# A change to a kernel

A Trainium2 kernel in raw Bass. Each change is traced through the code before it is run; then its result is given, and at the end why.

## The inputs

From the reference program:

~~~python
D_MODEL = 1024
BATCH = 1
SEQ = 2048
DEPTH = 1
EPS = 1e-6
HEAD_DIM = 64
GLA_HEADS = 4
GLA_DK = 48
GLA_DV = 96
GLA_WIDTH = GLA_HEADS * GLA_DV
GLA_GATE_RANK = 16
GLA_GATE_TEMP = 16.0
GLA_CHUNK = 64
LRU_WIDTH = 256
LRU_BLOCKS = 8
LRU_BLOCK = LRU_WIDTH // LRU_BLOCKS
LRU_C = 8.0
LRU_CONV = 4
SWA_HEADS = 6
SWA_WIDTH = SWA_HEADS * HEAD_DIM
DILATED_PATTERNS = ((128, 1), (512, 4), (2048, 16))
SWA_BLOCK = 128
ROPE_THETA = 500000.0
ROPE_DIM = HEAD_DIM // 4
MIX_WIDTH = GLA_WIDTH + LRU_WIDTH + SWA_WIDTH
FFN_DIM = 2816
FFN_CONV = 3
IN_SPLITS = (GLA_HEADS * GLA_DK, GLA_HEADS * GLA_DK, GLA_WIDTH, GLA_WIDTH, GLA_GATE_RANK,
             LRU_WIDTH, LRU_WIDTH, SWA_WIDTH, SWA_WIDTH, SWA_WIDTH)
IN_COLS = sum(IN_SPLITS)
kernel_name = 'hymba_style_gla_rglru_dilated_swa_trunk'
_drawn_inputs = setup_inputs
def setup_inputs(seed: int = 0) -> dict:
    key = jax.random.key(seed)
    ks = jax.random.split(key, 22)
    a0 = jax.random.uniform(ks[12], (DEPTH, LRU_WIDTH), jnp.float32, minval=0.9, maxval=0.999)
    a_base = a0 ** (1.0 / LRU_C)
    lru_lambda = jnp.log(a_base) - jnp.log1p(-a_base)
    return {
        'x': jax.random.normal(ks[0], (BATCH, SEQ, D_MODEL), jnp.float32),
        'norm_mix': _gain(ks[1], (DEPTH, D_MODEL)),
        'w_in': _normal(ks[2], (DEPTH, D_MODEL, IN_COLS), D_MODEL ** -0.5),
        'gla_w_gate': _normal(ks[3], (DEPTH, GLA_GATE_RANK, GLA_HEADS * GLA_DK), GLA_GATE_RANK ** -0.5),
        'gla_b_gate': _normal(ks[4], (DEPTH, GLA_HEADS * GLA_DK), 0.1),
        'gla_norm': _gain(ks[5], (DEPTH, GLA_DV)),
        'lru_conv_w': _normal(ks[6], (DEPTH, LRU_CONV, LRU_WIDTH), LRU_CONV ** -0.5),
        'lru_conv_b': _normal(ks[7], (DEPTH, LRU_WIDTH), 0.02),
        'lru_w_a': _normal(ks[8], (DEPTH, LRU_BLOCKS, LRU_BLOCK, LRU_BLOCK), LRU_BLOCK ** -0.5),
        'lru_b_a': _normal(ks[9], (DEPTH, LRU_WIDTH), 0.1),
        'lru_w_x': _normal(ks[10], (DEPTH, LRU_BLOCKS, LRU_BLOCK, LRU_BLOCK), LRU_BLOCK ** -0.5),
        'lru_b_x': _normal(ks[11], (DEPTH, LRU_WIDTH), 0.1),
        'lru_lambda': lru_lambda,
        'lru_norm': _gain(ks[13], (DEPTH, LRU_WIDTH)),
        'swa_norm': _gain(ks[14], (DEPTH, SWA_WIDTH)),
        'w_out': _normal(ks[15], (DEPTH, MIX_WIDTH, D_MODEL), MIX_WIDTH ** -0.5),
        'norm_ffn': _gain(ks[16], (DEPTH, D_MODEL)),
        'ffn_w_up': _normal(ks[17], (DEPTH, D_MODEL, 2 * FFN_DIM), D_MODEL ** -0.5),
        'ffn_conv_w': _normal(ks[18], (DEPTH, FFN_CONV, 2 * FFN_DIM), FFN_CONV ** -0.5),
        'ffn_conv_b': _normal(ks[19], (DEPTH, 2 * FFN_DIM), 0.02),
        'ffn_w_down': _normal(ks[20], (DEPTH, FFN_DIM, D_MODEL), FFN_DIM ** -0.5),
        'norm_final': _gain(ks[21], (D_MODEL,)),
    }
def setup_inputs(seed=0):
    import zlib
    import numpy as np
    out = dict(_drawn_inputs(seed))
    spreads = {}
    factors = {'gla_b_gate': 4.209, 'lru_b_a': 5.98, 'lru_b_x': 4.622, 'ffn_conv_b': 4.633}
    for name, (base, spread) in spreads.items():
        noise = np.random.default_rng([zlib.crc32(name.encode()), seed]).standard_normal(out[name].shape)
        drawn = base * np.exp(spread * noise) if base else spread * noise
        out[name] = __import__('jax').numpy.asarray(drawn.astype(out[name].dtype))
    for name, factor in factors.items():
        out[name] = (out[name] * factor).astype(out[name].dtype)
    return out
~~~

## The kernel

This version passes the check below. Parts that the changes do not touch are left out, as marked.

~~~python
from contextlib import ExitStack
import numpy as np
import concourse.bass as bass
from concourse import mybir
F32 = mybir.dt.float32
F32R = mybir.dt.float32r
BF16 = mybir.dt.bfloat16
ALU = mybir.AluOpType
ACT = mybir.ActivationFunctionType
AX = mybir.AxisListType
P = 128
D = 1024
KT = D // P
S = 2048
NB = 512
BLOCKS = S // NB
# ... lines 17 to 20 left out
GH = 4
# ... lines 22 to 24 left out
CH = 128
# ... lines 26 to 40 left out
STAGED_AT = FRONT_ORIGIN - 12288
X_RING = 3
QK_FIRST = FRONT_ORIGIN + 45088
ATTENTION_CONSTS = FRONT_ORIGIN + 61056
MASKED = 188416
LARGEST = float(np.finfo(np.float32).max)
HD = 64
# ... lines 48 to 51 left out
def product(pe, out, w_hi, w_lo, x_hi, x_lo, steps, x_ready=None, ready_before=0):
    n = len(w_hi)
    for k in steps:
# ... lines 55 to 58 left out
        last = pe.matmul(out, w_lo[k], x_hi[k], start=False, stop=(k == n - 1))
    return last
def three_passes(pe, out, w_hi, w_lo, x_hi, x_lo, first, last, resumed=False):
    pe.matmul(out, w_hi, x_hi, start=first, stop=False, skip_group_check=resumed)
    pe.matmul(out, w_hi, x_lo, start=False, stop=False, skip_group_check=resumed)
    return pe.matmul(out, w_lo, x_hi, start=False, stop=last, skip_group_check=resumed)
def mixer_front(nc, x_t, norm_gain, w_tiles, rope, proj_t, gate_w, gate_b, chunk_starts, causal, ident, gla_gain, lr_consts, lr_gate_w, mix_t,
                stored, first_in, qk_first, idb, ident_bf, mask, masks):
    with ExitStack() as ctx:
# ... lines 68 to 79 left out
        staged = nc.alloc_sbuf_tensor_at("ip_staged", [P, 2, NB], F32, offset=STAGED_AT)
# ... lines 81 to 108 left out
        scores = placed("gl_scores", [P, GH, CH], 25088)
# ... lines 110 to 211 left out
        scores_ready = sem("gl_scores_ready")
# ... lines 213 to 228 left out
        def blk(b):
            return slice(b * NB, (b + 1) * NB)
# ... lines 231 to 249 left out
        def _(sp):
# ... lines 251 to 268 left out
            def store(n):
# ... lines 270 to 272 left out
                elif is_rope(n):
# ... lines 274 to 276 left out
                sp.dma_start(proj_t[t][:, blk(b)], staged[:, n % 2, :]).then_inc(stored[n % 2], 16)
# ... lines 278 to 313 left out
            def gl_load_low(j):
                at = slice(j * CH, (j + 1) * CH)
# ... lines 316 to 319 left out
            def gl_load_qkv(j):
                at = slice(j * CH, (j + 1) * CH)
# ... lines 322 to 327 left out
            def gl_load_r(j):
                at = slice(j * CH, (j + 1) * CH)
# ... lines 330 to 338 left out
            def load_first_of_attention():
# ... lines 340 to 342 left out
                sp.dma_start(idb[:, :], ident_bf).then_inc(first_in, 16)
                sp.dma_start(mask[:, :, :], masks).then_inc(first_in, 16)
                for a, t in ((0, T_CQ), (1, T_CK)):
                    sp.dma_start(qk_first[:, a, :, :], proj_t[t:t + GROUPS, :, blk(0)].rearrange("g p s -> p g s")).then_inc(first_in, 16)
# ... lines 347 to 390 left out
        def _(pool):
            pool.wait_ge(gain_in, 16)
            def scale_weights(t):
# ... lines 394 to 398 left out
                pool.tensor_tensor(at, at, gain[:, :].unsqueeze(2).to_broadcast([P, KT, P]),
# ... lines 400 to 404 left out
            def rotate(n):
# ... lines 406 to 410 left out
                pool.tensor_tensor(staged[:, n % 2, :], staged[:, n % 2, :], tables[:, n % 2, 0, :], ALU.mult).then_inc(rp_cos, 1)
# ... lines 412 to 432 left out
        def _(act):
# ... lines 434 to 457 left out
            def curve(n):
                act.wait_ge(bank_free, 8 + n + 1)
                at = staged[:, n % 2, :]
# ... lines 461 to 614 left out
        def _(dve):
# ... lines 616 to 643 left out
            def drain(n):
                dve.wait_ge(product_done, n + 1)
                dve.wait_ge(stored[n % 2], 16 * (n // 2 + 1))
                at, bank, scale = staged[:, n % 2, :], banks[bank_of(n)][:, :], rstd[:, blk(place(n)[1])]
                if T_CQ <= place(n)[0] < T_CK:
                    dve.scalar_tensor_tensor(out=at, in0=bank, scalar=HD ** -0.5, in1=scale, op0=ALU.mult, op1=ALU.mult).then_inc(bank_free, 1)
                else:
                    dve.tensor_tensor(at, bank, scale, ALU.mult).then_inc(bank_free, 1)
            def turn_pairs(n):
# ... lines 653 to 655 left out
                elif ropes_up_to(n) == 1:
                    dve.wait_ge(lr_out_ready, LT * BLOCKS)
                dve.stream_shuffle(turned_pair[:, n % 2, :], staged[:, n % 2, :], ROTATE).then_inc(rp_turned, 1)
            def add_rotated(n):
                dve.wait_ge(rp_sin, ropes_up_to(n))
                dve.wait_ge(rp_cos, ropes_up_to(n))
                at = staged[:, n % 2, :]
# ... lines 663 to 709 left out
            def gl_zero():
                dve.memset(scores[:, :, :], 0.0).then_inc(gl_zeroed, 1)
# ... lines 712 to 716 left out
            def gl_decays(j):
# ... lines 718 to 727 left out
                mid = halves(cum[:, :, :])[:, :, 31:32].to_broadcast([P, 2 * GP, 64])
# ... lines 729 to 734 left out
                end = cum[:, :, CH - 1:CH].to_broadcast([P, GP, CH])
                dve.tensor_tensor(k_end[:, j % 2, :, :], end, cum[:, :, :], ALU.subtract).then_inc(ends_ready, 1)
                border = cum[:, :, 63:64].to_broadcast([P, GP, 64])
# ... lines 738 to 761 left out
            def gl_mask(j):
# ... lines 763 to 765 left out
                for b in range(2):
                    sc = scores[:, :, :].rearrange("p (m b) i -> p m b i", b=2)[:, :, b, :]
# ... lines 768 to 770 left out
                ins.then_inc(scores_ready, 1)
# ... lines 772 to 786 left out
            def gl_scale_outputs(j):
# ... lines 788 to 790 left out
                dve.tensor_tensor(o_n[:, :].rearrange("p (h v) -> p h v", v=DV), o_all[:, j % 4, :].rearrange("p (h v) -> p h v", v=DV),
                                  gl_rstd[:, j % 4, :].unsqueeze(2).to_broadcast([P, GH, DV]), ALU.mult).then_inc(o_n_ready, 1)
# ... lines 793 to 857 left out
        def _(pe):
# ... lines 859 to 875 left out
            def project(n, first, last):
                t, b = place(n)
                p = t % 2
                ins = product(pe, banks[bank_of(n)][:, :],
                              [w_hi[:, p, k, :] for k in range(KT)], [w_lo[:, p, k, :] for k in range(KT)],
                              [x_hi[:, k, blk(b)] for k in range(KT)], [x_lo[:, k, blk(b)] for k in range(KT)],
                              range(first, last), x_ready if n < FIRST and t == 0 else None, KT * b)
                if last == KT:
# ... lines 884 to 929 left out
            def gl_inner(j):
# ... lines 931 to 933 left out
                for h in range(GH):
                    m, b = h // 2, h % 2
                    rows = slice(64 * b, 64 * b + DK)
# ... lines 937 to 953 left out
            def gl_output(j, h):
                if h == 0:
                    pe.wait_ge(scores_ready, j + 1)
# ... lines 957 to 960 left out
                pe.matmul(out, scores[:, h, :], v_tok[:, h * DV:(h + 1) * DV], start=True, stop=False)
# ... lines 962 to 1006 left out
HEADS = 6
GROUPS = HEADS // 2
DILATIONS = (1, 4, 16)
SPAN = 128
TILES_0 = S // SPAN
DOUBLE = 8
FIRST_1 = TILES_0 + DOUBLE
TURNS = FIRST_1 + TILES_0
OW = HD + 1
ROW = HEADS * (OW + 1)
NEG = HEADS * OW
CW = HEADS * HD
# ... lines 1019 to 1021 left out
def attention_blocks():
# ... lines 1023 to 1027 left out
    for b in range(S // (DILATIONS[1] * SPAN)):
        for r in range(DILATIONS[1]):
            yield 1, r, b
def dilated_attention(nc, proj_t, ident, swa_gain, v_scratch, o_scratch, mix_t, w_down, s_t,
                      proj_stored, first_in, qk_first, idb, mask, w_slabs, w_loaded, w_first_loaded, mix_loaded, out_stored, w_raw, mix_in, w_first, mix_fifth, mix_even_hi):
    with ExitStack() as ctx:
# ... lines 1034 to 1040 left out
        qkv = sb("qkv", [P, 3, GROUPS, S])
        idf = sb("idf", [P, P])
        gain = sb("gain", [P, GROUPS])
        eps = sb("eps", [P, 1])
        q_s = sb("q_s", [P, 2, GROUPS, 2 * SPAN])
        k_s = sb("k_s", [P, 2, GROUPS, 2 * SPAN])
        v_tok = sb("v_tok", [P, V_RING, HEADS, OW])
        probs = sb("probs", [P, GROUPS, 4 * SPAN])
        probs_t = sb("probs_t", [P, GROUPS, 4 * SPAN])
# ... lines 1050 to 1058 left out
        out = sb("out", [P, 2, GROUPS, NB])
        w_sums = sb("w_sums", [P, W_RING, 4, OC * P])
        masked = nc.alloc_sbuf_tensor_at("at_masked", [P, GROUPS, 2, 2 * SPAN], F32, offset=MASKED)
        def bank(name, n=1):
            return ctx.enter_context(nc.psum_tensor("at_" + name, [P, n * NB], F32))
        s_pair = [bank(f"s{i}", 2)[:, :].rearrange("p (h k) -> p h k", h=2) for i in range(2)]
# ... lines 1065 to 1073 left out
        qk_in = [sem(f"qk_in{b}") for b in range(BLOCKS)]
        values_in = [sem(f"values_in{b}") for b in range(BLOCKS)]
        cleared = sem("cleared")
        q_staged = sem("q_staged")
        staged = sem("staged")
        scores_ready = sem("scores_ready")
        max_ready = sem("max_ready")
        probs_ready = sem("probs_ready")
# ... lines 1082 to 1109 left out
        def blk(b):
            return slice(b * NB, (b + 1) * NB)
        def double(j):
            return TILES_0 <= j < FIRST_1
        def tokens(a, j):
            pat, r, b = blocks[j]
            at = qkv[:, a, :, :]
            if pat == 2:
                return at.rearrange("p g (i c q) -> p g q c i", c=4, q=4)[:, :, r, 2 * b:2 * b + 2, :]
            dil = DILATIONS[pat]
            first = dil * SPAN * b + r
            return at[:, :, first:first + dil * (SPAN - 1) + 1:dil]
        def tokens_before(a, j):
            pat, r, b = blocks[j]
            dil = DILATIONS[pat]
            first = dil * SPAN * max(b - 1, 0) + r
            return qkv[:, a, :, first:first + dil * (SPAN - 1) + 1:dil]
        def rows_of(scratch, j):
            pat, r, b = blocks[j]
            if pat == 2:
                return scratch.rearrange("(i c q) w -> q i c w", c=4, q=4)[r, :, 2 * b:2 * b + 2, :]
            dil = DILATIONS[pat]
            first = dil * SPAN * b + r
            return scratch[first:first + dil * (SPAN - 1) + 1:dil, :].unsqueeze(1)
        def v_slot(j):
            return 2 * (j - TILES_0) % V_RING if double(j) else j % V_RING
        def v_half(j, half):
            pat, r, b = blocks[j]
            if pat == 2:
                return v_slot(j) + half
            if b == 0:
                return v_slot(j) if half == 0 else (v_slot(j) + V_RING - 1 if pat == 0 else v_slot(j) + 4) % V_RING
            return v_slot(j) if half else (j - (1 if pat == 0 else 4)) % V_RING
        def v_known(engine, j):
            if j < TILES_0:
                engine.wait_ge(v_ready, j + 1)
            elif double(j):
                engine.wait_ge(v_in[v_slot(j)], 16 * ((j - TILES_0) // 4 + 1))
            else:
                engine.wait_ge(v_in[v_slot(j)], 16 * ((j - FIRST_1) // V_RING + 1 + (2 if v_slot(j) % 2 == 0 else 0)))
# ... lines 1150 to 1156 stand in the diff
            return weight[:, i % 2, which, 0:parts(i), :].unsqueeze(3).to_broadcast([P, parts(i), HEADS, OW])
        def sums_at(i):
            return o_sb[:, i % 2, 0:parts(i), 0:NEG]
        def rows_at(i):
            return rows[:, (i - TILES_0) % R_RING, 0:parts(i), 0:NEG]
        @block.sync
        def _(sp):
            def load_one(b, a, t, landed):
                sp.dma_start(qkv[:, a, :, blk(b)], proj_t[t:t + GROUPS, :, blk(b)].rearrange("g p s -> p g s")).then_inc(landed[b], 16)
            def store_sums(i):
                if i < TILES_0:
                    sp.wait_ge(o_taken, i + 1)
                    sp.wait_ge(neg_saved, i + 1)
                else:
                    sp.wait_ge(joined, i - TILES_0 + 1)
                sp.dma_start(rows_of(o_scratch[0 if i < TILES_0 else 1], i), o_sb[:, i % 2, 0:parts(i), :]).then_inc(stored[i % 2], 16)
            def store_values(b):
                sp.wait_ge(v_ready, b + 1)
                sp.dma_start(v_scratch[b * SPAN:(b + 1) * SPAN, :], v_tok[:, v_slot(b), :, :].rearrange("p h d -> p (h d)")).then_inc(v_stored, 16)
            def load_values(j):
                if j == TILES_0:
                    sp.wait_ge(v_stored, 16 * TILES_0)
                if double(j):
                    sp.wait_ge(o_done, min(TILES_0, 8 + 2 * (j - TILES_0) + 3) if j < TILES_0 + 4 else j - 4 + 1)
                elif j < FIRST_1 + V_RING:
                    sp.wait_ge(o_done, FIRST_1 - 4 + v_slot(j) // 2 + 1)
                else:
                    sp.wait_ge(o_done, j - 4 + 1)
                at = v_slot(j)
                sp.dma_start(v_tok[:, at:at + parts(j), :, :].rearrange("p c h d -> p c (h d)"), rows_of(v_scratch, j)).then_inc(v_in[at], 16)
            def load_rows(j):
                m = j - TILES_0
                if j < FIRST_1:
# ... lines 1190 to 1197 left out
                sp.dma_start(rows[:, m % R_RING, 0:parts(j), :], rows_of(o_scratch[0 if j < FIRST_1 else 1], j)).then_inc(rows_in[m % R_RING], 16)
# ... lines 1199 to 1224 left out
            for b in range(BLOCKS):
                load_one(b, 0, T_CQ, qk_in)
                load_one(b, 1, T_CK, qk_in)
                if b:
                    load_one(b, 2, T_CV, values_in)
            for j in range(TURNS):
# ... lines 1231 to 1245 left out
                if TILES_0 <= j and j + 2 < TURNS:
                    load_values(j + 2)
                if TILES_0 <= j - 2 < FIRST_1:
                    store_sums(j - 2)
                if TILES_0 <= j and j + 2 < TURNS:
                    load_rows(j + 2)
                if j >= FIRST_1 + 8 and (j - FIRST_1) % 4 == 0:
                    store_out((j - FIRST_1) // 4 - 2)
                if j + 3 == TURNS:
# ... lines 1255 to 1257 left out
            for p in range(2):
                sp.wait_ge(stored[p], 16 * FIRST_1 // 2)
        @block.gpsimd
        def _(pool):
            def stage(j):
                if j >= TILES_0 + 2:
                    pool.wait_ge(scores_ready, GROUPS * (j - 1))
                elif j == TILES_0:
                    for b in range(BLOCKS):
                        pool.wait_ge(qk_in[b], 32)
                if double(j):
                    for c in range(2):
                        pool.tensor_copy(k_s[:, j % 2, :, c * SPAN:(c + 1) * SPAN], tokens(1, j)[:, :, c, :]).then_inc(staged, 1)
                else:
                    pool.tensor_copy(k_s[:, j % 2, :, 0:SPAN], tokens_before(1, j)).then_inc(staged, 1)
                    pool.tensor_copy(k_s[:, j % 2, :, SPAN:2 * SPAN], tokens(1, j)).then_inc(staged, 1)
                    pool.tensor_copy(q_s[:, j % 2, :, 0:SPAN], tokens(0, j)).then_inc(staged, 1)
            def log_weights(i):
                m = i - TILES_0
                n = parts(i)
# ... lines 1278 to 1291 left out
            def make_diagonal(i):
                f = i - FIRST_1
                if f == 0:
                    pool.wait_ge(consts_in, 16)
                pool.wait_ge(rstd_ready, f + 1)
                if f >= 2:
                    pool.wait_ge(turned_out, f - 1)
                pool.tensor_scalar(diagonal[:, i % 2, :], idf[:, :], ss[:, i % 2, :], None, ALU.mult).then_inc(diagonal_ready, 1)
            def sum_weights(i):
                pool.wait_ge(neg_saved, i + 3)
                pool.wait_ge(w_in[i % W_RING], 32 * (i // W_RING + 1))
                at = w_sums[:, i % W_RING, :, :]
                pool.tensor_tensor(at[:, 3, :], at[:, 2, :], at[:, 3, :], ALU.add).then_inc(w_summed, 1)
                pool.wait_ge(w_summed, 4 * i + 1)
                pool.tensor_tensor(at[:, 2, :], at[:, 0, :], at[:, 2, :], ALU.subtract).then_inc(w_summed, 1)
                pool.wait_ge(w_summed, 4 * i + 2)
                pool.tensor_tensor(at[:, 0, :], at[:, 3, :], at[:, 0, :], ALU.subtract).then_inc(w_summed, 1)
                pool.wait_ge(w_summed, 4 * i + 3)
                pool.tensor_tensor(at[:, 1, :], at[:, 1, :], at[:, 0, :], ALU.subtract).then_inc(w_summed, 1)
            pool.memset(v_tok[:, :, :, :], 1.0).then_inc(ones_set, 1)
            for i in range(KP):
                sum_weights(i)
            for j in range(TILES_0 - 1, TURNS + 4):
                if j + 1 < FIRST_1:
                    stage(j + 1)
                if TILES_0 <= j - 2 < TURNS:
                    weigh(j - 2)
                    join(j - 2)
                if FIRST_1 <= j - 3 < TURNS:
                    make_diagonal(j - 3)
                if FIRST_1 <= j + 1 < TURNS:
                    stage(j + 1)
                if TILES_0 <= j - 1 < TURNS:
                    log_weights(j - 1)
        def staged_after(j):
            return 2 * (j - TILES_0 + 1) if double(j) else 2 * DOUBLE + 3 * (j - FIRST_1 + 1)
        @block.scalar
        def _(act):
            def exps(j, g):
                act.wait_ge(max_ready, GROUPS * j + (g + 1))
                if j:
                    act.wait_ge(pt_done, GROUPS * j + (g - 2))
                n = 2 * SPAN // parts(j)
                for hh in range(2):
                    for c in range(parts(j)):
                        at = slice(2 * SPAN * hh + n * c, 2 * SPAN * hh + n * (c + 1))
                        negated = j >= FIRST_1
                        ins = act.activation(probs[:, g, at], (masked[:, g] if negated else scores_at(j, g))[:, hh, n * c:n * (c + 1)], ACT.Exp,
                                             bias=neg[:, j % 2, c, 2 * g + hh:2 * g + hh + 1], scale=-1.0 if negated else 1.0)
                ins.then_inc(probs_ready, 1)
            def turned_odd(i):
                act.wait_ge(pt_done, GROUPS * i + 2)
                if i:
                    act.wait_ge(o_done, i)
                act.activation(probs_t[:, 1, :], t_bank[(i + 1) % 2][:, :], ACT.Copy).then_inc(pt_odd, 1)
            def take_values(b):
                act.wait_ge(vt_done, b + 1)
                if b == 0:
                    act.wait_ge(ones_set, 1)
                if b >= V_RING:
                    act.wait_ge(o_done, b - V_RING + 2)
                    act.wait_ge(v_stored, 16 * (b - V_RING + 1))
                act.activation(v_tok[:, v_slot(b), :, 0:HD], v_bank[:, 0:CW].rearrange("p (h d) -> p h d", h=HEADS), ACT.Copy).then_inc(v_ready, 1)
            def stage_queries(j):
                if j == TILES_0:
                    for b in range(BLOCKS):
                        act.wait_ge(qk_in[b], 32)
                if j >= TILES_0 + 2:
                    act.wait_ge(scores_ready, GROUPS * (j - 1))
                act.activation(q_s[:, j % 2, :, :].rearrange("p g (c i) -> p g c i", c=2), tokens(0, j), ACT.Copy).then_inc(q_staged, 1)
            def weights(i):
                act.wait_ge(apart, 2 * (i - TILES_0 + 1))
                at = weight[:, i % 2, :, 0:parts(i), :]
                act.activation(at, at, ACT.Exp).then_inc(weight_ready, 1)
            def norm(i):
                f = i - FIRST_1
                act.wait_ge(o_f_ready, f + 1)
                if f >= 2:
                    act.wait_ge(diagonal_ready, f - 1)
                if f:
                    act.wait_ge(squared, f)
                act.activation(squares[:, :], o_f[:, i % 2, :], ACT.Square, accum_out=ss[:, i % 2, :]).then_inc(squared, 1)
                act.wait_ge(squared, f + 1)
                act.activation(ss[:, i % 2, :], ss[:, i % 2, :], ACT.Ln, bias=eps[:, :], scale=1.0 / CW).then_inc(ln_ready, 1)
                act.wait_ge(ln_ready, f + 1)
                act.activation(ss[:, i % 2, :], ss[:, i % 2, :], ACT.Exp, scale=-0.5).then_inc(rstd_ready, 1)
            act.preload_act_table_set("natural_log_exp_and_others")
            act.wait_ge(cleared, 1)
            for j in range(TURNS + 5):
                if j < TURNS:
                    exps(j, 0)
                if j < FIRST_1:
                    exps(j, 1)
                if 0 <= j - 1 < TURNS:
                    turned_odd(j - 1)
                if FIRST_1 <= j < TURNS:
                    exps(j, 1)
                if j < TURNS:
                    exps(j, 2)
                if TILES_0 <= j - 1 < TURNS:
                    weights(j - 1)
                if j < TILES_0:
                    take_values(j)
                if TILES_0 <= j + 2 < FIRST_1:
                    stage_queries(j + 2)
                if FIRST_1 <= j - 2 < TURNS:
                    norm(j - 2)
                if j == TURNS:
                    act.wait_ge(w_first_loaded, 16)
                    act.activation(w_first[:, 0, :, :], w_raw[:, 0, :, 0:P], ACT.Copy).then_inc(first_hi_ready, 1)
                if j == TURNS + 1:
                    for k in range(4):
                        act.wait_ge(mix_loaded[k], 16)
                        act.activation(mix_even_hi[:, k, :], mix_in[:, k, :], ACT.Copy)
        @block.vector
        def _(dve):
            dve.memset(eps[:, :], EPS).then_inc(cleared, 1)
            def maxima(j, g):
                dve.wait_ge(scores_ready, GROUPS * j + (g + 1))
                if g == 0 and 2 <= j < TILES_0 + 2:
                    dve.wait_ge(neg_saved, j - 1)
                elif g == 0 and j >= 2:
                    dve.wait_ge(apart, 2 * (j - 1 - TILES_0))
                at = scores_at(j, g)
                if double(j):
                    dve.tensor_reduce(neg[:, j % 2, :, 2 * g:2 * g + 2].rearrange("p c h -> p h c"), at.rearrange("p h (c k) -> p h c k", c=2),
                                      AX.X, ALU.max, negate=True).then_inc(max_ready, 1)
                elif j < FIRST_1:
                    dve.tensor_reduce(neg[:, j % 2, 0, 2 * g:2 * g + 2], at, AX.X, ALU.max, negate=True).then_inc(max_ready, 1)
                else:
                    dve.wait_ge(probs_ready, GROUPS * (j - 1) + g + 1)
                    for hh in range(2):
                        ins = dve.tensor_tensor_reduce(masked[:, g, hh, :], at[:, hh, :], mask[:, 1 if blocks[j][2] else 0, :], -1.0, LARGEST,
                                                       ALU.add, ALU.min, neg[:, j % 2, 0, 2 * g + hh:2 * g + hh + 1])
                    ins.then_inc(max_ready, 1)
            def turned_even(i, g):
                dve.wait_ge(pt_done, GROUPS * i + (g + 1))
                if i:
                    dve.wait_ge(o_done, i)
                dve.tensor_copy(probs_t[:, g, :], t_bank[(i + g) % 2][:, :]).then_inc(pt_even, 1)
            def find_low(i):
                m, n = i - TILES_0, parts(i)
                dve.wait_ge(rows_in[m % R_RING], 16 * (m // R_RING + 1))
                dve.wait_ge(max_ready, GROUPS * (i + 1))
                dve.wait_ge(stored[i % 2], 16 * (min(i, FIRST_1) // 2))
                if m >= 2:
                    dve.wait_ge(apart, 2 * (m - 1))
                dve.tensor_tensor(o_sb[:, i % 2, 0:n, NEG:ROW], neg[:, i % 2, 0:n, :], rows[:, m % R_RING, 0:n, NEG:ROW], ALU.min
                                  ).then_inc(low_ready, 1)
            def take_sums(i):
                dve.wait_ge(o_done, i + 1)
                if i < TILES_0:
                    if i >= 2:
                        dve.wait_ge(stored[i % 2], 16 * (i // 2))
                    dve.tensor_copy(sums_at(i), o_pair[:, 0:1, 0:NEG]).then_inc(o_taken, 1)
                    dve.wait_ge(max_ready, GROUPS * (i + 1))
                    dve.tensor_copy(o_sb[:, i % 2, 0, NEG:ROW], neg[:, i % 2, 0, :]).then_inc(neg_saved, 1)
                else:
                    dve.wait_ge(weight_ready, i - TILES_0 + 1)
                    if i >= FIRST_1 + 2:
                        dve.wait_ge(o_f_ready, i - FIRST_1 - 1)
                    else:
                        dve.wait_ge(stored[i % 2], 16 * (i // 2))
                    dve.tensor_tensor(per_head(sums_at(i)), per_head(o_pair[:, 0:parts(i), 0:NEG]), weight_of(i, 0), ALU.mult).then_inc(o_taken, 1)
            def take_outputs(i):
                f = i - FIRST_1
                b, r = f // 4, f % 4
                dve.wait_ge(turned_out, f + 1)
                if f == 0:
                    dve.wait_ge(gain_in, 16)
                if r == 0 and b >= 2:
                    dve.wait_ge(out_stored[b % 2], 16 * (b // 2))
                dve.tensor_tensor(out[:, b % 2, :, r::4], v_bank[:, 0:CW].rearrange("p (g i) -> p g i", g=GROUPS),
                                  gain[:, :].unsqueeze(2).to_broadcast([P, GROUPS, SPAN]), ALU.mult).then_inc(out_ready, 1)
            def normalise(i):
                f = i - FIRST_1
                dve.wait_ge(joined, i - TILES_0 + 1)
                if f:
                    dve.wait_ge(o_f_ready, f)
                total = per_head(sums_at(i))[:, 0, :, :]
                dve.reciprocal(inverse[:, :, :], total[:, :, HD:OW]).then_inc(inverted, 1)
                dve.wait_ge(inverted, f + 1)
                if f >= 2:
                    dve.wait_ge(squared, f - 1)
                    dve.wait_ge(turned_out, f - 1)
                dve.tensor_tensor(o_f[:, i % 2, :].rearrange("p (h d) -> p h d", d=HD), total[:, :, 0:HD],
                                  inverse[:, :, :].to_broadcast([P, HEADS, HD]), ALU.mult).then_inc(o_f_ready, 1)
# ... lines 1479 to 1488 stand in the diff
                    dve.wait_ge(first_hi_ready, 1)
                    dve.tensor_tensor(w_first[:, 1, :, :], w_raw[:, 0, :, 0:P], w_first[:, 0, :, :].bitcast(F32), ALU.subtract)
                if 0 <= j - 1 < TURNS:
                    turned_even(j - 1, 2)
                if FIRST_1 <= j - 4:
                    take_outputs(j - 4)
                if j < TURNS:
                    maxima(j, 2)
                if TILES_0 <= j - 1 < TURNS:
                    find_low(j - 1)
                if 0 <= j - 1 < TURNS:
                    take_sums(j - 1)
        @block.tensor
        def _(pe):
            pe.wait_ge(first_in, 64)
            def turn_values(b):
                if b % 4 == 0:
                    pe.wait_ge(values_in[b // 4], 16)
                if b == 0:
                    pe.wait_ge(consts_in, 16)
                if b:
                    pe.wait_ge(v_ready, b)
# ... lines 1511 to 1549 stand in the diff
                    pe.wait_ge(pt_even, 2 * i + 1)
                elif i:
                    pe.wait_ge(pt_odd, i) if g == 0 else pe.wait_ge(pt_even, 2 * i)
                for c in range(4):
                    ins = pe.transpose(t_bank[(i + g) % 2][:, c * SPAN:(c + 1) * SPAN], probs[:, g, c * SPAN:(c + 1) * SPAN], idf[:, :])
                ins.then_inc(pt_done, 1)
            def sums(i, g):
                if g == 1:
                    pe.wait_ge(pt_odd, i + 1)
                else:
                    pe.wait_ge(pt_even, 2 * i + (1 if g == 0 else 2))
                if g == 0:
                    v_known(pe, i)
                    if i:
                        pe.wait_ge(o_taken, i)
                    if i == TILES_0:
                        pe.wait_ge(v_ready, TILES_0)
                for hh in range(2):
                    h = 2 * g + hh
                    for half in range(2):
                        to = o_pair[:, half if double(i) else 0, h * OW:(h + 1) * OW]
                        at = slice((2 * hh + half) * SPAN, (2 * hh + half + 1) * SPAN)
                        ins = pe.matmul(to, probs_t[:, g, at], v_tok[:, v_half(i, half), h, :], start=half == 0 or double(i),
                                        stop=half == 1 or double(i))
                if g == GROUPS - 1:
                    ins.then_inc(o_done, 1)
            def turn_outputs(i):
                f = i - FIRST_1
                pe.wait_ge(diagonal_ready, f + 1)
                if f:
                    pe.wait_ge(out_ready, f)
                else:
                    pe.wait_ge(o_taken, FIRST_1)
                for g in range(GROUPS):
                    ins = pe.matmul(v_bank[:, g * SPAN:(g + 1) * SPAN], o_f[:, i % 2, g * SPAN:(g + 1) * SPAN], diagonal[:, i % 2, :],
                                    start=True, stop=True)
                ins.then_inc(turned_out, 1)
# ... lines 1587 to 1607 stand in the diff
                    sums(j - 1, 2)
def shape_constants():
    def bf16_bits(v):
        return (np.ascontiguousarray(v).view(np.uint32) >> 16).astype(np.uint16)
    rot = HD // 4
    inv = (np.float32(500000.0) ** (-np.arange(0, rot, 2, dtype=np.float32) / np.float32(rot))).astype(np.float32)
    angle = np.arange(S, dtype=np.float32)[None, :] * inv[:, None]
    rope = np.zeros((P, 2, S), np.float32)
    rope[:, 0] = 1.0
    for head in range(2):
        lo = slice(head * HD, head * HD + rot // 2)
        hi = slice(head * HD + rot // 2, head * HD + rot)
        rope[lo, 0] = rope[hi, 0] = np.cos(angle)
        rope[lo, 1], rope[hi, 1] = -np.sin(angle), np.sin(angle)
    q = np.arange(SPAN)[:, None]
    k = np.arange(SPAN)[None, :]
    masks = np.full((P, 3, 2 * SPAN), -1e30, np.float32)
    masks[:, 0, :SPAN] = np.where(k <= q, 0.0, -1e30)
    masks[:, 1, :SPAN] = np.where(k >= q, 0.0, -1e30)
    masks[:, 1, SPAN:] = np.where(k <= q, 0.0, -1e30)
    masks[:, 2, :SPAN] = masks[:, 2, SPAN:] = np.where(k <= q, 0.0, -1e30)
    ident = np.eye(P, dtype=np.float32)
    return {"rope": rope, "masks": bf16_bits(masks), "ident": ident,
            "ident_bf": bf16_bits(ident)}
FFN = 2816
PAIRS = FFN // P
OUT_SLABS = KT // 2
HALVES = 2
HALF = S // HALVES
HB = HALF // NB
TAPS = 3
OC = KT // 2
KP = PAIRS // 2
# ... lines 1641 to 1646 left out
def output_projection(nc, block, used, mix_t, x_t, w_slabs, norm_gain, rstd, x2_t, h_t, origin, w_loaded, mix_loaded, out_stored,
                      w_raw, mix_in, w_first, mix_fifth, mix_even,
                      x2_stored, h_in, slab_in, slabs, h_raw, h_lo, h_hi, slab, slab_sums, slot, squares, total):
    with ExitStack() as ctx:
# ... lines 1651 to 1694 left out
        def blk(b):
            return slice(b * NB, (b + 1) * NB)
# ... lines 1697 to 1769 left out
        def _(act):
# ... lines 1771 to 1773 left out
            def weights_high(n):
                act.wait_ge(w_loaded[n % 2], 16 * (n // 2 + 1))
                to = slice(n * 2 * P, (n + 1) * 2 * P if n else P)
                act.activation(w_hi[:, :, to], w_raw[:, n % 2, :, :] if n else w_raw[:, 0, :, 0:P], ACT.Copy).then_inc(w_hi_ready, 1)
# ... lines 1778 to 1847 left out
        def _(dve):
            dve.memset(ones[:, :], 1.0).then_inc(consts_ready, 1)
            dve.memset(eps[:, :], EPS).then_inc(consts_ready, 1)
            def second_low():
                dve.wait_ge(second_hi_ready, 1)
                at = slice(P, 2 * P)
                dve.tensor_tensor(w_lo[:, :, at], w_raw[:, 0, :, P:], w_hi[:, :, at].bitcast(F32), ALU.subtract).then_inc(second_ready, 1)
            def weights_low(n):
                dve.wait_ge(w_hi_ready, n + 1)
                at = slice(n * 2 * P, (n + 1) * 2 * P if n else P)
# ... lines 1858 to 1882 left out
            def combine(o, k):
# ... lines 1884 to 1889 left out
                elif o == T3:
                    dve.wait_ge(t_ready, k + 1)
                    ins = dve.tensor_tensor(second[:, k, :], second[:, KH + k, :], second[:, k, :], ALU.subtract)
                elif o == T2:
# ... lines 1894 to 1927 left out
        def _(pe):
# ... lines 1929 to 1946 left out
            for b in range(BLOCKS):
                if b:
                    pe.wait_ge(mix_ready, KT * (b + 1))
                for m in range(KT):
# ... lines 1951 to 1959 left out
                    cols = slice(m * P, (m + 1) * P)
# ... lines 1961 to 1967 left out
def conv_ffn(nc, block, used, op_product_done, op_added, op_first_low_ready, op_slab_summed, op_summed, op_square_ready, x2_t, h_t, slabs, w_down, conv, gains, rstd, a_t, s_t, t_t, out_t, origin, x2_stored, h_in, slab_in,
             b_raw, b_lo, b_hi_first, raw, s12, ring_first, op_squares, op_total):
    with ExitStack() as ctx:
# ... lines 1971 to 2054 left out
        X, Y, Z, SUM = (0, 5), (1, 6), (2, 7), (4, 3)
# ... lines 2056 to 2098 left out
        def blk(b):
            return slice(b * NB, (b + 1) * NB)
        def in_half(half, b):
            return slice(half * HALF + b * NB, half * HALF + (b + 1) * NB)
# ... lines 2103 to 2114 left out
        def _(sp):
# ... lines 2116 to 2131 left out
            def store_t(half, g):
                i, I = g // 2, KP * half + g // 2
                at = slice(half * NB, (half + 1) * NB)
# ... lines 2135 to 2212 left out
        def _(pool):
            def combine_b(o):
                for k in range(KH):
# ... lines 2216 to 2218 left out
                    elif o == T2:
# ... lines 2220 to 2222 left out
                    elif o == T4:
# ... lines 2224 to 2298 left out
            for half in range(HALVES):
# ... lines 2300 to 2302 left out
                for g in range(PAIRS):
# ... lines 2304 to 2317 left out
                    elif g + 1 < PAIRS:
# ... lines 2319 to 2335 left out
        def _(act):
            def high_b(half, i):
# ... lines 2338 to 2340 left out
                elif o in NORM_AT:
# ... lines 2342 to 2347 left out
            def high_w(half, m):
# ... lines 2349 to 2356 left out
                elif half:
# ... lines 2358 to 2397 left out
            def high_step(half, n):
# ... lines 2399 to 2404 left out
                for i, to in enumerate((act_slot(half, n), weight_slot(half, n))):
                    act.activation(ring[to][:, 0, :], raw_at(half, n, i), ACT.Copy).then_inc(d_hi_ready, 1)
# ... lines 2407 to 2411 left out
            def square(half, t):
# ... lines 2413 to 2417 left out
                elif n >= 2:
# ... lines 2419 to 2513 left out
        def _(dve):
# ... lines 2515 to 2539 left out
            def move(half, g, q):
# ... lines 2541 to 2553 left out
                elif q == 1:
                    ins = dve.tensor_tensor(out, banks[Y[g % 2]][:, :], e[:, 2, :], ALU.add)
                elif q == 2:
# ... lines 2557 to 2560 left out
            def convolve(half, g, a):
# ... lines 2562 to 2565 left out
                elif g == 0:
# ... lines 2567 to 2580 left out
            def low_step(half, n):
                N = STEPS * half + n
                for i, to in enumerate((act_slot(half, n), weight_slot(half, n))):
                    dve.wait_ge(d_hi_ready, 2 * N + i + 1)
                    dve.tensor_tensor(ring[to][:, 1, :], raw_at(half, n, i), ring[to][:, 0, :].bitcast(F32),
                                      ALU.subtract).then_inc(d_lo_ready, 1)
            def drain(half, d):
# ... lines 2588 to 2590 left out
                for i in range(OC):
                    if d in (1, 2, 5):
                        dve.wait_ge(e_added, 3 * OC * half + OC * {1: 0, 2: 1, 5: 2}[d] + i + 1)
                    elif d in (3, 4):
# ... lines 2595 to 2663 left out
        def _(pe):
            def multiply(half, m):
# ... lines 2666 to 2676 left out
                elif name == "A01":
                    if G >= 2:
                        pe.wait_ge(moved, 4 * (G - 2) + 1)
                elif name == "S1":
                    if G >= 2:
                        pe.wait_ge(moved, 4 * (G - 2) + 4)
                elif name == "S4":
# ... lines 2684 to 2688 left out
                for k in range(KH):
                    if g == 0:
                        pe.wait_ge(b_lo_ready, 28 * half + 4 * HI_AT[o] + k + 1)
                    cols = slice(k * P, (k + 1) * P)
# ... lines 2693 to 2695 left out
            def down(half, n):
# ... lines 2697 to 2699 left out
                last = PAIRS * (half + 1) - 1
                pe.wait_ge(d_lo_ready, 2 * (N + 1))
                acts, weights = act_slot(half, n), weight_slot(half, n)
                for o in range(OC):
                    if i == 0 and q in (0, 2):
                        pe.wait_ge(moved, 4 * last + (0 if q == 0 else 4))
                        if half:
                            pe.wait_ge(std_ready, HB)
                    elif i == 0 and q == 1:
                        pe.wait_ge(e_down_ready, OC * half + o + 1)
                    elif i == 0:
                        pe.wait_ge(drained, OC * (GROUPS_OF_DRAINS * half + q - 3) + o + 1)
                    cols = slice(o * P, (o + 1) * P)
# ... lines 2713 to 2751 left out
def program(nc, t, out_t):
# ... lines 2753 to 2774 left out
    qk_first = nc.alloc_sbuf_tensor_at("at_qk_first", [P, 2, GROUPS, NB], F32, offset=QK_FIRST)
    idb = nc.alloc_sbuf_tensor_at("at_idb", [P, P], BF16, offset=ATTENTION_CONSTS)
    mask = nc.alloc_sbuf_tensor_at("at_mask", [P, 3, 2 * SPAN], BF16, offset=ATTENTION_CONSTS + 256)
# ... lines 2778 to 2789 left out
    with ExitStack() as ctx:
        ctx.enter_context(nc.sbuf_tensor("pad_to_1k", [P, 224], F32))
        mixer_front(nc, t["x_t"], t["norm_mix"], t["w_in"], t["rope"], proj_t, t["gla_w_gate"], t["gla_b_gate"], t["starts"], t["causal"], t["ident"],
                    t["gla_norm"], t["lru"], t["lru_w"], mix_t,
                    proj_stored, first_in, qk_first, idb, t["ident_bf"].bitcast(BF16), mask, t["masks"].bitcast(BF16))
        dilated_attention(nc, proj_t, t["ident"], t["swa_norm"], v_scratch, o_scratch, mix_t, t["w_down"], s_t,
                          proj_stored, first_in, qk_first, idb, mask,
# ... lines 2797 to 2809 left out
def kernel(**inputs):
# ... lines 2811 to 2817 left out
    sizes = (GH * DK, GH * DK, AW, AW, RANK, LW, LW, HEADS * HD, HEADS * HD, HEADS * HD)
# ... lines 2819 to 2852 left out
~~~

## The check

Each version is built for the chip and then run in the instruction-level simulator with its race detector on. The run must end, and the outputs must be finite and agree with the reference within bounds. A version can fail by a data race, a semaphore race, a deadlock, NaN or inf, wrong values, a read of memory that it has not written, or a refusal by the build. The simulator fills memory that was never written with NaN and refuses most reads of bytes that still belong to an earlier tile. The race detector takes semaphore waits and drains, with what follows from them, as order. Queue order serves between TensorE's matmuls and transposes, except in the row-tile case below; on another engine it does not order a compute instruction's write after an earlier compute instruction's read, whatever the distance. It also counts as data races, when nothing orders them, two engines on one PSUM bank and 32-partition quadrant, reads included; two matmuls from different row tiles of one tiling mode into one bank and quadrant; and two Pool instructions in which different Q7 cores both read or both write the same 16 partitions, the cores being counted from each operand's start partition. A wait on an engine's compute instruction covers its earlier compute instructions. Most reads of SBUF or PSUM bytes last written under another tensor's name are refused, padding included.

## Change 1, to the kernel above

~~~diff
--- before.py
+++ after.py
@@ -1150,7 +1150,9 @@
         def parts(j):
             return 2 if double(j) else 1
         def scores_at(j, g):
-            return s_pair[(GROUPS * j + g) % 2][:, :, 0:2 * SPAN]
+            n = GROUPS * j + g
+            at = n // 2 % 2 * 2 * SPAN
+            return s_pair[n % 2][:, :, at:at + 2 * SPAN]
         def per_head(x):
             return x.rearrange("p c (h d) -> p c h d", d=OW)
         def weight_of(i, which):
@@ -1479,10 +1481,9 @@
             for j in range(TURNS + 4):
                 if j < TURNS:
                     maxima(j, 0)
+                    maxima(j, 1)
                 if 0 <= j - 1 < TURNS:
                     turned_even(j - 1, 0)
-                if j < TURNS:
-                    maxima(j, 1)
                 if FIRST_1 <= j - 2 < TURNS:
                     normalise(j - 2)
                 if j == TURNS + 1:
@@ -1511,39 +1512,43 @@
                 for g in range(GROUPS):
                     ins = pe.transpose(v_bank[:, g * SPAN:(g + 1) * SPAN], qkv[:, 2, g, b * SPAN:(b + 1) * SPAN], idf[:, :])
                 ins.then_inc(vt_done, 1)
-            def scores(j, g):
+            def scores(j):
                 pat, r, b = blocks[j]
-                if g == 0:
-                    if pat == 0:
-                        if b == 4:
-                            pe.wait_ge(qk_in[0], 32)
-                        if b and b % 4 == 0:
-                            pe.wait_ge(qk_in[b // 4], 32)
-                    else:
-                        pe.wait_ge(staged, staged_after(j))
-                        if double(j):
-                            pe.wait_ge(q_staged, j - TILES_0 + 1)
-                if GROUPS * j + g >= GROUPS * FIRST_1 + 2:
-                    pe.wait_ge(max_ready, GROUPS * j + g - 1)
-                elif GROUPS * j + g >= 2:
-                    pe.wait_ge(probs_ready, GROUPS * j + g - 1)
-                at = mask[:, 2 if double(j) else 1 if b else 0, :]
-                to = scores_at(j, g)
+                n = GROUPS * j
+                if pat == 0:
+                    if b == 4:
+                        pe.wait_ge(qk_in[0], 32)
+                    if b and b % 4 == 0:
+                        pe.wait_ge(qk_in[b // 4], 32)
+                else:
+                    pe.wait_ge(staged, staged_after(j))
+                    if double(j):
+                        pe.wait_ge(q_staged, j - TILES_0 + 1)
+                if n - 2 >= GROUPS * FIRST_1:
+                    pe.wait_ge(max_ready, n - 1)
+                elif j:
+                    pe.wait_ge(probs_ready, n - 1)
                 if j < FIRST_1:
+                    at = mask[:, 2 if double(j) else 1 if b else 0, :]
                     for hh in range(2):
-                        pe.matmul(to[:, hh, :], idb[:, :], at, start=True, stop=False)
-                n = 2 * SPAN // parts(j)
-                for c in range(parts(j)):
+                        pe.matmul(s_pair[n % 2][:, hh, :].rearrange("p (s k) -> p s k", s=2), idb[:, :], at.unsqueeze(1).to_broadcast([P, 2, 2 * SPAN]),
+                                  start=True, stop=True)
                     for hh in range(2):
-                        heads = slice(HD * hh, HD * (hh + 1))
-                        if pat == 0:
-                            q = (qk_first if b < 4 else qkv)[heads, 0, g, b * SPAN:(b + 1) * SPAN]
-                            k = (qk_first if b < 4 else qkv)[heads, 1, g, max(b - 1, 0) * SPAN:max(b + 1, 2) * SPAN]
-                        else:
-                            q = q_s[heads, j % 2, g, c * SPAN:(c + 1) * SPAN]
-                            k = k_s[heads, j % 2, g, n * c:n * (c + 1)]
-                        ins = pe.matmul(to[:, hh, n * c:n * (c + 1)], q, k, start=j >= FIRST_1, stop=c == parts(j) - 1)
-                ins.then_inc(scores_ready, 1)
+                        pe.matmul(scores_at(j, 1)[:, hh, :], idb[:, :], at, start=True, stop=True)
+                k_n = 2 * SPAN // parts(j)
+                for g in range(GROUPS):
+                    to = scores_at(j, g)
+                    for c in range(parts(j)):
+                        for hh in range(2):
+                            heads = slice(HD * hh, HD * (hh + 1))
+                            if pat == 0:
+                                q = (qk_first if b < 4 else qkv)[heads, 0, g, b * SPAN:(b + 1) * SPAN]
+                                k = (qk_first if b < 4 else qkv)[heads, 1, g, max(b - 1, 0) * SPAN:max(b + 1, 2) * SPAN]
+                            else:
+                                q = q_s[heads, j % 2, g, c * SPAN:(c + 1) * SPAN]
+                                k = k_s[heads, j % 2, g, k_n * c:k_n * (c + 1)]
+                            ins = pe.matmul(to[:, hh, k_n * c:k_n * (c + 1)], q, k, start=j >= FIRST_1, stop=True, skip_group_check=j < FIRST_1)
+                    ins.then_inc(scores_ready, 1)
             def turn_probs(i, g):
                 pe.wait_ge(probs_ready, GROUPS * i + (g + 1))
                 if g == 2:
@@ -1587,21 +1592,16 @@
             for j in range(TURNS + 4):
                 now, last = j < TURNS, 0 <= j - 1 < TURNS
                 if now:
-                    scores(j, 0)
+                    scores(j)
                 if last:
                     turn_probs(j - 1, 0)
-                if now:
-                    scores(j, 1)
+                    turn_probs(j - 1, 1)
+                if j < TILES_0:
+                    turn_values(j)
                 if last:
-                    turn_probs(j - 1, 1)
                     sums(j - 1, 0)
                     turn_probs(j - 1, 2)
-                if now:
-                    scores(j, 2)
-                if last:
                     sums(j - 1, 1)
-                if j < TILES_0:
-                    turn_values(j)
                 if FIRST_1 <= j - 3 < TURNS:
                     turn_outputs(j - 3)
                 if last:
~~~

### Trace

1. The diff, hunk by hunk.
 - `scores_at`: with `n = GROUPS * j + g`, group n now sits in `s_pair[n % 2]` at column 0 or 256, chosen by `n // 2 % 2`. Each `s_pair` entry is two banks (one per `hh`) of 512 fp32.
 - DVE loop: `maxima(j, 1)` moves ahead of `turned_even(j - 1, 0)`. Semaphores raised: `max_ready`, `pt_even`.
 - `scores(j)`: all three groups in one call. There is one wait on `probs_ready` or `max_ready` per tile instead of one per group. A mask matmul fills the whole bank of pair n%2, a second fills the slot of group 1, and every matmul has `stop=True`.
 - PE loop: `scores(j)` once, then `turn_probs(j-1, 0)`, `turn_probs(j-1, 1)`, `turn_values(j)`, `sums(j-1, 0)`, `turn_probs(j-1, 2)`, `sums(j-1, 1)`, and so on.

2. Slots. n=0: pair 0, columns 0:256. n=1: pair 1, 0:256. n=2: pair 0, 256:512. n=3: pair 1, 256:512. n=4: pair 0, 0:256. n=5: pair 1, 0:256. So four slots rotate; groups n and n+2 share two banks in different halves. A bank holds 512 fp32, and 256+256 fits exactly.

3. Legality of the new mask matmul. The output `s_pair[n % 2][:, hh, :].rearrange("p (s k) -> p s k", s=2)` is [128, 2, 256], one bank. The moving operand is `at.unsqueeze(1).to_broadcast([P, 2, 2 * SPAN])`, 512 bf16 columns with a zero step. The limit of 512 output columns in one bank is met. `mask` and `idb` are covered by `pe.wait_ge(first_in, 64)`: two constant loads and two `qk_first` loads of 16 each. This closes.

4. Accumulation bits. Does a `start=True` matmul damage another group in the bank? The Trainium skill's PSUM page says that the flag clears has_written over the whole 2 KiB bank on the quadrants written, but not data. In tile j the wide mask sets the bits on all 512 columns of pair n%2, and groups n and n+2 then add with `start=False`. No other `start=True` touches those banks within the call. In the other pair the mask for n+1 clears the bits of the half that holds group n-1. That group has finished accumulating, and its data stay. From `FIRST_1` on, `start=j >= FIRST_1` overwrites each slot with no later add. Sums are therefore right.

5. Row tiles. Matmuls for `hh` 0 and 1 read different 64-row halves, but write `to[:, hh, ...]`, that is, different banks. All groups of one `hh` use the same row half. No two row tiles of one tiling mode meet in one bank.

6. Overwriting. Does the wait protect the slots that are rewritten? For j≥1 up to `FIRST_1`: `pe.wait_ge(probs_ready, n - 1)`, so groups 0..n-2 have been through `exps`. The wide mask covers both halves of pair n%2, which held groups n-2 and n-4: both are read. The slot of n+1 held n-3: read. For `FIRST_1 + 1` on, `max_ready` ≥ n-1 gives the same for DVE, the sole reader of scores of tiles from `FIRST_1` on; ACT's read of group 71, whose slot n=75 takes, is behind the wait `probs_ready` ≥ 72 of `turn_probs(23, 2)`. At j=FIRST_1=24, n=72 and n-2=70 < 72, so the wait is `probs_ready` ≥ 71, groups 0..70. Bytes are safe.

7. Banks. The other half of the pair that receives n+1 holds group n-1, which is group 2 of tile j-1. Is its reading finished before the PE writes? Take j=1, n=3. The wait is `probs_ready` ≥ 2: groups 0 and 1. The wide mask goes to pair 1, whose only reader was group 1: closed. Then `pe.matmul(scores_at(j, 1)[:, hh, :], idb[:, :], at, ...)` writes n=4: pair 0, columns 0:256, banks `hh` 0 and 1, all 128 partitions. Group 2 is in pair 0, columns 256:512, the same two banks and all four quadrants. Its readers are `maxima(0, 2)` on DVE and `exps(0, 2)` on ACT, which raise `max_ready` and `probs_ready` to 3. The PE has asked for only 2.

8. Does some other wait order it? Before `scores(1)` the PE has `scores(0)` and `turn_values(0)`, which wait on nothing from `exps(0, 2)` or `maxima(0, 2)`; `values_in`, `consts_in` and `first_in` are DMA counts. `turn_probs(0, 2)`, which waits `probs_ready` ≥ 3, comes after `scores(1)` in PE order. Nor does `probs_ready` ≥ 2 imply `maxima(0, 2)`: `exps(0, 1)` needs only `max_ready` ≥ 2. The removed code had, for g=1, `probs_ready` ≥ `GROUPS * j + g - 1` = 3, exactly this order.

9. A middle trip, j=10, n=30: wait `probs_ready` ≥ 29, groups 0..28. Group 29 is pair 1, 29//2%2=0, columns 0:256. The write of n=31 is pair 1, 31//2%2=1, columns 256:512, in the same banks. The latest earlier PE waits are those of `sums(8, 2)`, `pt_even` ≥ 18, from `turned_even(8, 2)`, which DVE issues before `maxima(9, 2)`. So the reads of group 29 are unordered. The last tile, j=39, n=117: `max_ready` ≥ 116 covers groups through 115; group 116 (pair 0) may still be under `tensor_tensor_reduce` while n=118 (pair 0) is written. Same fault.

10. Is a different half of a bank enough? The Trainium skill's PSUM page says that two engines on the same bank and quadrant collide even at disjoint columns, TensorE write against a ScalarE or VectorE read included. The check counts that as a data race. The suspicion stands as a fault.

11. Deadlock, for the new order. Up to `FIRST_1`, `scores(j)` needs `exps(j-1, 1)`, which needs `max_ready` 3(j-1)+2 and `pt_done` 3(j-1)-1; the latter comes from `turn_probs(j-2, 1)`, earlier in PE order; later, `scores(j)` needs `maxima(j-1, 1)`. `maxima(j, 1)` before `turned_even(j-1, 0)` needs `scores(j)` and, late on, `exps(j-1, 1)`; neither waits for `turned_even(j-1, 0)`. `turn_values(j)` needs `v_ready` ≥ j from `take_values(j-1)`, behind `exps(j-1, 2)` and `turned_odd(j-2)`, whose needs lie in earlier PE trips; DVE reaches `maxima(j-1, 2)` in its own trip j-1. `sums(j-1, 0)` needs `pt_even` 2(j-1)+1 from `turned_even(j-1, 0)`, whose `pt_done` comes from `turn_probs(j-1, 0)`, issued before it. No cycle shows.

12. Weighing. Values, bits, slots and progress hold. The mask (or, late, score) matmul of group n+1 shares both banks with group n-1, whose DVE and ACT reads nothing orders before it, from j=1 onward. The forecast is a PSUM bank conflict between TensorE and a reader, reported as a data race at the second tile.

Verdict before the run: it fails with a data race (chance of passing: 5 in 100).

### Result

The version failed with a data race.

~~~text
PsumBankConflict: PSUM bank conflict (core 0): DVE READ(at_s0) and the earlier PE WRITE(at_s0) both use PSUM bank 0, partitions 0-31, and nothing orders them: the earlier instruction is PE instruction #2789 and engine DVE is only synchronized with PE instructions through #2786.
Prior Instruction I-9438 :  PE Matmult out=[dt.float32@at_s0_set+256:[[1024, 128], [1, 256]]] in=[dt.float32@at_qk_first_57_set+2560:[[3072, 64], [1, 256]], dt.float32@at_qk_first_57_set+1024:[[3072, 64], [1, 128]]] start_tensor_calc=False stop_tensor_calc=True tile_size=(64, 128) tile_position=(0, 0) 
Current Instruction I-8380 : DVE TensorReduce wait:S[at_scores_ready]>=1 out=[dt.float32@at_neg_set:[[24, 128], [1, 2]]] in=[dt.float32@at_s0_set:[[1024, 128], [512, 2], [1, 256]]] op=AluOpType.max axis=AxisListType.X negate=True  update:S[at_max_ready]++1
~~~

## Trying a fix

The message is not step 7's pair. `maxima(0, 0)` waits `scores_ready` ≥ 1, which covers PE through #2786, group 0's last matmul. #2787 and #2788 are group 1's; #2789 is group 2's `hh` 0 matmul into `at_s0` from column 256, in bank 0, which the DVE reads. The new `scores_at` puts groups 0 and 2 of a tile in the same banks, and the fused `scores(j)` writes both without a stop.

Every maximum must wait for the whole tile's scores. Two more pairs need order: `maxima(j, 2)` against ACT's read in `exps(j, 0)`, before `FIRST_1`, and step 7's matmul of n+1 against the reads of n-1. Waits keep the fused call and four slots.

~~~diff
--- before.py
+++ after.py
@@ -1410,5 +1410,7 @@
             dve.memset(eps[:, :], EPS).then_inc(cleared, 1)
             def maxima(j, g):
-                dve.wait_ge(scores_ready, GROUPS * j + (g + 1))
+                dve.wait_ge(scores_ready, GROUPS * (j + 1))
+                if g == 2 and j < FIRST_1:
+                    dve.wait_ge(probs_ready, GROUPS * j + 1)
                 if g == 0 and 2 <= j < TILES_0 + 2:
                     dve.wait_ge(neg_saved, j - 1)
@@ -1526,7 +1528,7 @@
                         pe.wait_ge(q_staged, j - TILES_0 + 1)
                 if n - 2 >= GROUPS * FIRST_1:
-                    pe.wait_ge(max_ready, n - 1)
+                    pe.wait_ge(max_ready, n)
                 elif j:
-                    pe.wait_ge(probs_ready, n - 1)
+                    pe.wait_ge(probs_ready, n)
                 if j < FIRST_1:
                     at = mask[:, 2 if double(j) else 1 if b else 0, :]
~~~

Reads of a tile now follow all its matmuls, ACT's through `max_ready`; the next tile's matmuls follow all those reads. The added waits risk a deadlock. Up to `FIRST_1`, `scores(j)` needs `exps(j-1, 2)`, whose `pt_done` comes from `turn_probs(j-2, 2)`, earlier in PE order; later, it needs `maxima(j-1, 2)`. `maxima(j, 2)` needs `exps(j, 0)`, whose `pt_done` comes from `turn_probs(j-1, 0)`, already awaited by `turned_even(j-1, 0)`. No cycle shows; left-out waits remain the main doubt. Chance of passing: 86 in 100.

The patched version passed the check.

The pass shows that the patch clears the reported conflict and that no deadlock follows; the raised wait on `scores_ready` is the one that orders the reported pair. "Every maximum must wait" is loose: `maxima(j, 1)` reads the other pair, needs only its own group's scores, and stands behind `maxima(j, 0)` on the DVE anyway. The patch gives up the overlap of a tile's first maximum with its later scores. The raised wait in `scores(j)` also holds the tile's first matmuls, into pair n%2, which share no bank with group n-1. No run tested the other two waits alone, and the patched version was not run on a chip.

## Why change 1 failed

The Trainium skill's PSUM page gives the rule: two engines on one bank and quadrant collide even at disjoint columns, two reads included. Semaphore counts that protect a slot's bytes are therefore not enough when another slot fills the rest of its bank. Before the change, group 2 waited `probs_ready` ≥ `GROUPS * j + g - 1`, which is 1 in tile 0. That put group 0's readers on both engines ahead of group 2's write.

That page reports error status and mostly wrong data for the reader, so a run on a chip can go wrong when the two accesses overlap in time.

The trace in hindsight. The trace reached a PSUM bank conflict through another pair of accesses. Step 7 found group n+1 of the next tile written beside unread group n-1; step 10 gave the right rule. That second fault follows from the printed waits, but no run showed it alone. Step 2 noted that "groups n and n+2 share two banks", but nothing tested that pair inside one tile, neither the write of group 2 beside the read of group 0 nor the reads of both by two engines.

Step 12's "from j=1 onward" is true of the pair it names, but its "at the second tile" is false: the half-bank sharing already conflicts at j=0, in the first tile. The patched version keeps the order of calls, adds waits and runs to its end, which supports the progress argument of step 11.

To carry over. When several results share a PSUM bank on the same quadrants and the waits between them are merged or dropped, check each reader released by an early result's increment against the later writes into that bank and those quadrants, in the same call and in the next tile, and against another engine's reads of any result there.
